# Rebalancing the VectorE and GpSimd shares of the low-part weight split, with naming and layout edits in the expert gating, expert output and scatter code

A Trainium2 kernel in raw Bass, reviewed for correctness before it was run.

## The reference

~~~python
import math
import jax, jax.numpy as jnp
from jax import lax
import numpy as np
D_MODEL = 1024
BATCH = 1
SEQ = 256
DEPTH = 2
CHUNK = 64
N_HEADS = 16
HEAD_DIM = 64
IDX_HEADS = 8
IDX_DIM = 64
TOPK_MAX = 256
A_QBLOCK = 64
B_QBLOCK = 128
ROPE_THETA = 10000.0
D_FF = 2816
N_EXPERTS = 8
TOP_K = 2
RMS_EPS = 1e-6
kernel_name = "yoco_dsa_fox_moe_trunk"
def rms_norm(x, g):
    xf = x.astype(jnp.float32)
    y = xf * lax.rsqrt(jnp.mean(xf * xf, axis=-1, keepdims=True) + RMS_EPS)
    return (y * g.astype(jnp.float32)).astype(x.dtype)
def rope_tables(seq_len, dim):
    pos = jnp.arange(seq_len, dtype=jnp.float32)
    inv_freq = 1.0 / (ROPE_THETA ** (jnp.arange(0, dim, 2, dtype=jnp.float32) / dim))
    ang = pos[:, None] * inv_freq[None, :]
    return jnp.cos(ang), jnp.sin(ang)
def apply_rope(x, cos, sin):
    half = x.shape[-1] // 2
    c = cos[None, :, None, :].astype(x.dtype)
    s = sin[None, :, None, :].astype(x.dtype)
    x1, x2 = x[..., :half], x[..., half:]
    return jnp.concatenate([x1 * c - x2 * s, x2 * c + x1 * s], axis=-1)
def to_blocks(a, qb):
    b, s = a.shape[0], a.shape[1]
    return a.reshape(b, s // qb, qb, *a.shape[2:]).swapaxes(0, 1)
def from_blocks(a):
    a = a.swapaxes(0, 1)
    return a.reshape(a.shape[0], a.shape[1] * a.shape[2], *a.shape[3:])
def swiglu(x, w_gate_up, w_down):
    gu = x @ w_gate_up
    g, u = jnp.split(gu, 2, axis=-1)
    return (jax.nn.silu(g) * u) @ w_down
def moe_swiglu(x, w_router, w_gate_up, w_down):
    logits = (x @ w_router).astype(jnp.float32)
    top_vals, top_idx = lax.top_k(logits, TOP_K)
    gates = jax.nn.softmax(top_vals, axis=-1)
    combine = jnp.sum(jax.nn.one_hot(top_idx, N_EXPERTS, dtype=jnp.float32)
                      * gates[..., None], axis=-2).astype(x.dtype)
    out = jnp.zeros_like(x)
    for e in range(N_EXPERTS):
        out = out + combine[..., e:e + 1] * swiglu(x, w_gate_up[e], w_down[e])
    return out
def mixer_a(hn, w_in, w_out, cos, sin):
    B, S, _ = hn.shape
    hd = N_HEADS * HEAD_DIM
    splits = [hd, 2 * hd, 3 * hd, 3 * hd + IDX_HEADS * IDX_DIM,
              3 * hd + IDX_HEADS * IDX_DIM + IDX_DIM]
    p = hn @ w_in
    q, k, v, qi, ki, wi = jnp.split(p, splits, axis=-1)
    q = apply_rope(q.reshape(B, S, N_HEADS, HEAD_DIM), cos, sin)
    k = apply_rope(k.reshape(B, S, N_HEADS, HEAD_DIM), cos, sin)
    v = v.reshape(B, S, N_HEADS, HEAD_DIM)
    qi = apply_rope(qi.reshape(B, S, IDX_HEADS, IDX_DIM), cos, sin)
    ki = apply_rope(ki[:, :, None, :], cos, sin)[:, :, 0, :]
    wi = wi * (IDX_HEADS ** -0.5)
    k_sel = min(TOPK_MAX, S // 4)
    scale = HEAD_DIM ** -0.5
    key_pos = jnp.arange(S)
    def block(args):
        qb, qib, wib, b0 = args
        t = b0 * A_QBLOCK + jnp.arange(A_QBLOCK)
        limit = (t // CHUNK + 1) * CHUNK
        visible = key_pos[None, :] < limit[:, None]
        sc = jnp.einsum('bqhd,bsd->bqhs', qib, ki).astype(jnp.float32)
        idx_score = jnp.einsum('bqhs,bqh->bqs', jax.nn.relu(sc), wib.astype(jnp.float32))
        idx_score = jnp.where(visible[None], idx_score, -jnp.inf)
        _, sel = lax.top_k(idx_score, k_sel)
        valid = sel < limit[None, :, None]
        kg = jax.vmap(lambda a, i: a[i])(k, sel)
        vg = jax.vmap(lambda a, i: a[i])(v, sel)
        logits = jnp.einsum('bqhd,bqkhd->bqhk', qb, kg).astype(jnp.float32) * scale
        logits = jnp.where(valid[:, :, None, :], logits, -jnp.inf)
        probs = jax.nn.softmax(logits, axis=-1).astype(qb.dtype)
        return jnp.einsum('bqhk,bqkhd->bqhd', probs, vg)
    nb = S // A_QBLOCK
    o = lax.map(block, (to_blocks(q, A_QBLOCK), to_blocks(qi, A_QBLOCK),
                        to_blocks(wi, A_QBLOCK), jnp.arange(nb)))
    o = from_blocks(o).reshape(B, S, N_HEADS * HEAD_DIM)
    return o @ w_out
def shared_kv(h, g, w_kv, b_f):
    B, S, _ = h.shape
    hd = N_HEADS * HEAD_DIM
    hn = rms_norm(h, g)
    p = hn @ w_kv
    k, v, f_logit = jnp.split(p, [hd, 2 * hd], axis=-1)
    k = k.reshape(B, S, N_HEADS, HEAD_DIM)
    v = v.reshape(B, S, N_HEADS, HEAD_DIM)
    log_f = jax.nn.log_sigmoid(f_logit.astype(jnp.float32) + b_f.astype(jnp.float32))
    cum_log_f = jnp.cumsum(log_f, axis=1)
    return k, v, cum_log_f
def mixer_b(hn, w_q, w_out, k, v, cum_log_f):
    B, S, _ = hn.shape
    q = (hn @ w_q).reshape(B, S, N_HEADS, HEAD_DIM)
    scale = HEAD_DIM ** -0.5
    f_keys = cum_log_f.transpose(0, 2, 1)
    key_pos = jnp.arange(S)
    def block(args):
        qb, fq, b0 = args
        t = b0 * B_QBLOCK + jnp.arange(B_QBLOCK)
        causal = key_pos[None, :] <= t[:, None]
        logits = jnp.einsum('bqhd,bshd->bhqs', qb, k).astype(jnp.float32) * scale
        logits = logits + fq.transpose(0, 2, 1)[..., None] - f_keys[:, :, None, :]
        logits = jnp.where(causal[None, None], logits, -jnp.inf)
        probs = jax.nn.softmax(logits, axis=-1).astype(qb.dtype)
        return jnp.einsum('bhqs,bshd->bqhd', probs, v)
    nb = S // B_QBLOCK
    o = lax.map(block, (to_blocks(q, B_QBLOCK), to_blocks(cum_log_f, B_QBLOCK),
                        jnp.arange(nb)))
    o = from_blocks(o).reshape(B, S, N_HEADS * HEAD_DIM)
    return o @ w_out
def setup_inputs(seed: int = 0) -> dict:
    key = jax.random.key(seed)
    ks = jax.random.split(key, 20)
    n_a = DEPTH // 2
    n_b = DEPTH - n_a
    n_dense = (DEPTH + 1) // 2
    n_moe = DEPTH // 2
    hd = N_HEADS * HEAD_DIM
    a_in_width = 3 * hd + IDX_HEADS * IDX_DIM + IDX_DIM + IDX_HEADS
    out_scale = (2.0 * DEPTH) ** -0.5
    def w(k, shape, fan_in, extra=1.0):
        return jax.random.normal(k, shape, jnp.float32) * (fan_in ** -0.5) * extra
    def gain(k, shape):
        return 1.0 + 0.02 * jax.random.normal(k, shape, jnp.float32)
    return {
        "x": jax.random.normal(ks[0], (BATCH, SEQ, D_MODEL), jnp.float32),
        "a_norm": gain(ks[1], (n_a, D_MODEL)),
        "a_w_in": w(ks[2], (n_a, D_MODEL, a_in_width), D_MODEL),
        "a_w_out": w(ks[3], (n_a, hd, D_MODEL), hd, out_scale),
        "kv_norm": gain(ks[4], (D_MODEL,)),
        "w_kv": w(ks[5], (D_MODEL, 2 * hd + N_HEADS), D_MODEL),
        "b_f": 3.0 + 0.5 * jax.random.normal(ks[6], (N_HEADS,), jnp.float32),
        "b_norm": gain(ks[7], (n_b, D_MODEL)),
        "b_w_q": w(ks[8], (n_b, D_MODEL, hd), D_MODEL),
        "b_w_out": w(ks[9], (n_b, hd, D_MODEL), hd, out_scale),
        "ffn_norm": gain(ks[10], (DEPTH, D_MODEL)),
        "dense_w_gate_up": w(ks[11], (n_dense, D_MODEL, 2 * D_FF), D_MODEL),
        "dense_w_down": w(ks[12], (n_dense, D_FF, D_MODEL), D_FF, out_scale),
        "moe_router": w(ks[13], (n_moe, D_MODEL, N_EXPERTS), D_MODEL),
        "moe_w_gate_up": w(ks[14], (n_moe, N_EXPERTS, D_MODEL, 2 * D_FF), D_MODEL),
        "moe_w_down": w(ks[15], (n_moe, N_EXPERTS, D_FF, D_MODEL), D_FF, out_scale),
        "final_norm": gain(ks[16], (D_MODEL,)),
    }
def reference(x, a_norm, a_w_in, a_w_out, kv_norm, w_kv, b_f, b_norm, b_w_q,
              b_w_out, ffn_norm, dense_w_gate_up, dense_w_down, moe_router,
              moe_w_gate_up, moe_w_down, final_norm):
    S = x.shape[1]
    n_a = DEPTH // 2
    cos, sin = rope_tables(S, HEAD_DIM)
    h = x
    k_sh = v_sh = f_sh = None
    for i in range(DEPTH):
        if i < n_a:
            h = h + mixer_a(rms_norm(h, a_norm[i]), a_w_in[i], a_w_out[i], cos, sin)
        else:
            if i == n_a:
                k_sh, v_sh, f_sh = shared_kv(h, kv_norm, w_kv, b_f)
            j = i - n_a
            h = h + mixer_b(rms_norm(h, b_norm[j]), b_w_q[j], b_w_out[j], k_sh, v_sh, f_sh)
        hn = rms_norm(h, ffn_norm[i])
        if i % 2 == 0:
            h = h + swiglu(hn, dense_w_gate_up[i // 2], dense_w_down[i // 2])
        else:
            h = h + moe_swiglu(hn, moe_router[i // 2], moe_w_gate_up[i // 2], moe_w_down[i // 2])
    return rms_norm(h, final_norm)
_drawn_inputs = setup_inputs
def setup_inputs(seed=0):
    import zlib
    import numpy as np
    out = dict(_drawn_inputs(seed))
    spreads = {}
    factors = {'kv_norm': 3.601, 'b_norm': 8.0, 'final_norm': 2.862}
    for name, (base, spread) in spreads.items():
        noise = np.random.default_rng([zlib.crc32(name.encode()), seed]).standard_normal(out[name].shape)
        drawn = base * np.exp(spread * noise) if base else spread * noise
        out[name] = __import__('jax').numpy.asarray(drawn.astype(out[name].dtype))
    for name, factor in factors.items():
        out[name] = (out[name] * factor).astype(out[name].dtype)
    return out
~~~

## The kernel before

This version passed the check below.

Parts that the change does not touch are left out, as marked.

~~~python
from contextlib import ExitStack
import numpy as np
import concourse.bass as bass
from concourse import mybir
F32 = mybir.dt.float32
F32R = mybir.dt.float32r
I32 = mybir.dt.int32
ALU = mybir.AluOpType
ACT = mybir.ActivationFunctionType
AX_X = mybir.AxisListType.X
P = 128
SEQ = 256
D = 1024
HEADS = 16
HD = 64
IDX_HEADS = 8
F = 2816
EXPERTS = 8
CHUNK = 64
TOPK = 64
EPS = 1e-6
T = SEQ // P
KC = D // P
FB = F // 256
HALF = 512
UNIT = 4 * HALF
A_TAIL = HD + IDX_HEADS
LOG = P + SEQ
BLOCKS = [
# ... lines 30 to 36 left out
WIDTH = {"tail_a": A_TAIL, "tail_f": HEADS, "router": EXPERTS}
B_A, B_OUT_A, B_Q, B_KV, B_OUT_B, B_ROUTER = range(0, 8), range(8, 10), range(10, 12), range(12, 17), range(17, 19), 19
B_FORGET = B_KV[2]
SPREAD_BEHIND = {B_OUT_A[-1]: 2, B_Q[-1]: 4, B_OUT_B[-1]: 6}
NORM_BEHIND = {B_OUT_A[-1]: 1, B_OUT_B[-1]: 3}
BEFORE_ATTENTION = (B_A[-1], B_KV[-1])
BEFORE_ROUTING = (B_OUT_B[-1], B_ROUTER)
SPREAD_A, SPREAD_B = 1, 5
FFN_UNITS = 3 * FB
# ... lines 46 to 48 left out
DENSE_U = first_unit(9) + 2
PRE = first_unit(B_ROUTER) + 1
MOE_UNITS = EXPERTS * FFN_UNITS
RING_PRE = 6
RING = 11
SPLIT = 3
TURN_LAG, PV_LAG, OUT_LAG, SPREAD_LAG = 1, 2, 2, 4
STEPS = HEADS + SPREAD_LAG
AHEAD = 3
ROUTE_EXP, ROUTE_CHOSEN, ROUTE_STEPS = 5, 9, 17
ZEROED = 4
PICKS_TURN = 3
NEG = -1e30
TAKEN = -3e38
def unit_words(u):
    for b, (kind, _) in enumerate(BLOCKS):
        if kind in WIDTH and first_unit(b) == u:
            return KC * WIDTH[kind]
    return UNIT
def gate_up_unit(b, half):
    return 3 * b - (1 if b else 0) + half
def down_unit(b, blocks=FB):
    return 3 * b + (4 if b < blocks - 1 else 2)
def expert_unit(n, what, half=0):
    second, n = divmod(n, EXPERTS * FB)
    at = gate_up_unit(n, half) if what == "gate_up" else down_unit(n, EXPERTS * FB)
    return second * MOE_UNITS + at
def dve_part(words):
    return (words * 21 // 32) // 8 * 8
class Count:
    def __init__(self, sem, n=0):
        self.sem, self.n = sem, n
    def by(self, instruction, k=1):
        instruction.then_inc(self.sem, k)
        self.n = self.n + k
        return self.n
def trunk(nc, x, pre_stream, moe_stream, gain_cols, final_norm, b_f, consts, out):
    with ExitStack() as ctx:
        def sb(name, shape, dt=F32):
            return ctx.enter_context(nc.sbuf_tensor(name, shape, dt))
        def sem(name):
            return ctx.enter_context(nc.semaphore(name))
        raw = sb("raw", [P, RING * UNIT])
        w_hi = sb("w_hi", [P, SPLIT, UNIT], F32R)
        w_lo = sb("w_lo", [P, SPLIT, UNIT], F32R)
        x_hi = sb("x_hi", [P, KC, SEQ], F32R)
        x_lo = sb("x_lo", [P, KC, SEQ], F32R)
        hid_hi = sb("hid_hi", [P, 2, 2, SEQ], F32R)
        hid_lo = sb("hid_lo", [P, 2, 2, SEQ], F32R)
        y_hi = sb("y_hi", [P, D], F32R)
        y_lo = sb("y_lo", [P, D], F32R)
        pickT = sb("pickT", [P, SEQ], F32R)
        h = sb("h", [P, T, D])
        xhat = sb("xhat", [P, T, D])
        scratch = sb("scratch", [P, 2304])
        cst = sb("cst", [P, 5 * P + LOG + 4 * HD])
# ... lines 105 to 110 left out
        ps = ctx.enter_context(nc.psum_tensor("ps", [P, 8, HALF], F32))
# ... lines 112 to 137 left out
        tailT = by_column[:, 0:SEQ]
        neg_fT = by_column[0:HEADS // 2, :].rearrange("p (o t) -> p o t", o=2)
        at = [0]
        def part(n):
# ... lines 142 to 191 left out
        def raw_slot(u):
# ... lines 193 to 196 left out
            return s, (sum(1 for v in range(PRE) if v % RING_PRE == s)) + m // RING + 1
        def raw_at(s, words):
            return raw[:, s * UNIT:s * UNIT + words]
        def words_of(u):
            return unit_words(u) if u < PRE else UNIT
        SPREAD = [0, None, 1, 3, 2, None, 4]
# ... lines 203 to 212 left out
        TURNING = [b for b, (kind, _) in enumerate(BLOCKS) if kind.startswith(("rope", "copy", "tail_a"))]
        ROPING = [b for b, (kind, _) in enumerate(BLOCKS) if kind.startswith(("rope", "tail_a"))]
        TURNED = T * len(TURNING)
# ... lines 216 to 238 left out
        TAILS = [b for b, (kind, _) in enumerate(BLOCKS) if kind in WIDTH]
# ... lines 240 to 253 left out
        def _(sp):
            sp.dma_start(ident, consts[:, 0:P]).then_inc(ident_landed, 16)
            sp.dma_start(h[:, :, :], x[0].rearrange("(t p) d -> p t d", p=P)).then_inc(x_landed, 16)
            def load(u):
                words = words_of(u)
                s, _ = raw_slot(u)
                src = pre_stream[u, :, 0:words] if u < PRE else moe_stream[u - PRE, :, :]
                sp.dma_start(raw_at(s, words), src).then_inc(landed[s], 16)
            def split_done(n):
                sp.wait_ge(lo_made_dve, n)
# ... lines 264 to 295 left out
        def _(act):
            def hi(u):
# ... lines 298 to 300 left out
                if u >= SPLIT:
                    act.wait_ge(used, u - (SPLIT - 1))
                nc.scalar.activation(w_hi[:, u % SPLIT, 0:words], raw_at(s, words), ACT.Copy).then_inc(hi_made, 1)
            fetched = [0]
            def fetch_table(function):
# ... lines 306 to 410 left out
            def forget_rows():
                act.wait_ge(f_out, 2)
                act.dma_start(kT[HD:HD + 1, 0, :, :], neg_fT[:, 0, :]).then_inc(f_landed, 16)
                act.dma_start(kT[0:1, 1, :, :], neg_fT[:, 1, :]).then_inc(f_landed, 16)
            def attention(k):
                for n in range(STEPS):
# ... lines 417 to 481 left out
            for t in range(T):
                nc.scalar.activation(r_exp[:, t, :], r_in[:, t, 0:EXPERTS], ACT.Exp, bias=r_neg[:, t:t + 1]).then_inc(route_exp, 1)
            for b in BEFORE_ROUTING:
                use(units_of(b)[-1])
# ... lines 486 to 511 left out
            def expert(it, e, last):
                for b in range(2, FB if last else FB + 2):
# ... lines 514 to 518 left out
                    if b == PICKS_TURN:
                        act.wait_ge(block_turned, it * 2 + (TURNED + e + 1))
                        nc.scalar.activation(pickT[:, :], ps[:, 4 + n % 2, 0:256], ACT.Copy)
                        nc.scalar.activation(slot_gate, ps[:, 4 + n % 2, 256:257], ACT.Copy).then_inc(turned_out, 1)
                    silu_moe(it, n)
                    split_behind(it, expert_unit(n, "gate_up", 1), last)
# ... lines 525 to 530 left out
            def y_out_of_psum(it, e):
                moe_used(act, it, expert_unit(FB * e + FB - 1, "down"))
                act.wait_ge(turned_out, it * 2 + (TURNED + e + 1))
                for c in range(2):
                    nc.scalar.activation(y_hi[:, c * HALF:(c + 1) * HALF], ps[:, c, :], ACT.Copy,
                                         scale=slot_gate).then_inc(evict_act, 1)
            def experts(second):
                e0, n0, m0 = EXPERTS * second, EXPERTS * FB * second, MOE_UNITS * second
# ... lines 539 to 553 left out
                expert(0, e0 + EXPERTS - 2, False)
                expert(0, e0 + EXPERTS - 1, True)
            experts(0)
            with act.If(act.value_load(flag[0:1, 0:1], min_val=0, max_val=1) > 0):
# ... lines 558 to 562 left out
        def _(dve):
            def lo(u):
                words = words_of(u)
                s, _ = raw_slot(u)
                n = dve_part(words)
                dve.wait_ge(hi_made, u + 1)
                nc.vector.tensor_tensor(w_lo[:, u % SPLIT, 0:n], raw_at(s, n), w_hi[:, u % SPLIT, 0:n].bitcast(F32),
                                        ALU.subtract).then_inc(lo_made_dve, 1)
            def norm(n):
                c = 2 * n
                dve.wait_ge(squares, 2 * (n + 1))
                nc.vector.tensor_scalar(ms[:, c:c + 2], ssq[:, c:c + 2], 1.0 / D, EPS, ALU.mult, ALU.add).then_inc(mean_made, 1)
                dve.wait_ge(std_made, n + 1)
                nc.vector.reciprocal(rstd[:, c:c + 2], std[:, c:c + 2]).then_inc(rstd_made, 1)
                dve.wait_ge(rstd_made, n + 1)
                if n == 3:
                    for t in range(T):
                        nc.vector.tensor_scalar(xhat[:, t, :], h[:, t, :], rstd[:, c + t:c + t + 1], None,
                                                ALU.mult).then_inc(xhat_made, 1)
            def spread(s, rounds=range(KC // 2)):
                for j in rounds:
                    for c in chunks_of(s, j):
# ... lines 585 to 587 left out
                        hi_part = x_hi[:, c, :].bitcast(F32)
                        if g is None:
                            ins = nc.vector.tensor_tensor(x_lo[:, c, :], src, hi_part, ALU.subtract)
                        else:
                            ins = nc.vector.scalar_tensor_tensor(x_lo[:, c, :], src, gains[:, g * KC + c:g * KC + c + 1],
                                                                 hi_part, ALU.mult, ALU.subtract)
                        ins.then_inc(spread_lo, 1)
            f_steps = Count(f_step)
            def rope(b):
                kind, _ = BLOCKS[b]
                heads = 1 if kind == "tail_a" else 8
                for t in range(T):
# ... lines 600 to 604 left out
                    if kind == "tail_a":
                        nc.vector.tensor_scalar(wi[:, t, :], ps[:, bank_of(b, t), HD:A_TAIL], rstd_of(b, t),
                                                IDX_HEADS ** -0.5, ALU.mult, ALU.mult).then_inc(rope_cos, 1)
                    s = sin[:, t, :].rearrange("p (j d) -> p j d", j=2)
                    nc.vector.scalar_tensor_tensor(
                        stage[:, t, 0:heads * HD].rearrange("p (h n) -> p h n", n=HD),
                        ps[:, bank_of(b, t), 0:heads * HD].rearrange("p (h n) -> p h n", n=HD), rstd_of(b, t),
                        cos[:, t, :].unsqueeze(1).to_broadcast([P, heads, HD]), ALU.mult, ALU.mult).then_inc(rope_cos, 1)
                    for j in range(2):
                        ins = nc.vector.scalar_tensor_tensor(w[:, :, j, :], src[:, :, 1 - j, :], rstd_of(b, t),
                                                             s[:, j:j + 1, :].to_broadcast([P, heads, HD // 2]),
                                                             ALU.mult, ALU.mult)
                        ins.then_inc(rope_cos if j == 0 else evict_dve, 1)
            def forget():
                b = B_FORGET
                for t in range(T):
                    block_ready(dve, b, t)
                    nc.vector.scalar_tensor_tensor(fz[:, t, :], ps[:, bank_of(b, t), 0:HEADS], rstd_of(b, t), bf_rows[:, :],
                                                   ALU.mult, ALU.add).then_inc(evict_dve, 1)
                dve.wait_ge(evict_dve, evict_of(b, T - 1)[1])
                zf = fz.rearrange("p t n -> p (t n)")
                f_steps.by(nc.vector.scalar_tensor_tensor(fa[:, :], zf, -1.0, zf, ALU.mult, ALU.max))
                f_steps.by(nc.vector.tensor_scalar(f_tok.rearrange("p t n -> p (t n)"), zf, 0.0, None, ALU.min))
            def forget_sum():
                dve.wait_ge(f_ln, 1)
                dve.wait_ge(f_step, 2)
                f_steps.by(nc.vector.tensor_tensor(lf[:, :], f_tok.rearrange("p t n -> p (t n)"), fl[:, :], ALU.subtract))
            def forget_out():
                dve.wait_ge(f_cum, 1)
                nc.vector.tensor_copy(f_tok.rearrange("p t n -> p (t n)"), ps[:, 6, 0:2 * HEADS]).then_inc(f_out, 1)
                nc.vector.tensor_scalar(neg_fT, ps[0:HEADS // 2, 7, :].rearrange("c (o t) -> c o t", o=2), -1.0, None, ALU.mult).then_inc(f_out, 1)
            def after_block(b):
                kind, c = BLOCKS[b]
                if b in ROPING:
                    rope(b)
                elif kind == "res":
                    for t in range(T):
                        block_ready(dve, b, t)
                        cols = h[:, t, c * HALF:(c + 1) * HALF]
                        nc.vector.tensor_tensor(cols, ps[:, bank_of(b, t), :], cols, ALU.add).then_inc(evict_dve, 1)
                elif kind == "tail_f":
                    forget()
                elif kind == "router":
                    for t in range(T):
                        block_ready(dve, b, t)
                        nc.vector.tensor_scalar(r_in[:, t, 0:EXPERTS], ps[:, bank_of(b, t), 0:EXPERTS], rstd_of(b, t), None,
                                                ALU.mult).then_inc(evict_dve, 1)
            scores = Count(score_step)
            spans = ((slice(0, P), slice(0, P)), (slice(P, LOG), slice(2 * P, LOG)))
            def add_scores():
                for i in range(IDX_HEADS):
                    dve.wait_ge(relu_done, i + 1)
                    if i:
                        dve.wait_ge(score_step, scores.n)
                    for t, (cols, _) in enumerate(spans):
                        if i == 0:
                            scores.by(nc.vector.tensor_scalar(score[:, cols], relu[:, 0, cols], wi[:, t, 0:1], None, ALU.mult))
                        else:
                            scores.by(nc.vector.scalar_tensor_tensor(score[:, cols], relu[:, i % 2, cols], wi[:, t, i:i + 1],
                                                                     score[:, cols], ALU.mult, ALU.add))
                dve.wait_ge(score_step, scores.n)
                for t, (_, own) in enumerate(spans):
# ... lines 667 to 676 left out
            def blocks(bs):
                for b in bs:
# ... lines 679 to 693 left out
                    if b == 6:
                        assert rounds[0] * 8 == TOPK
                        nc.vector.tensor_scalar(masks[:, :], score[:, :], TAKEN / 2, NEG, ALU.is_gt, ALU.mult).then_inc(mask_made, 1)
                    after_block(b)
                    if s:
# ... lines 699 to 703 left out
            def attention(k):
                for n in range(STEPS):
                    if n < HEADS:
                        g = k * HEADS + n
                        dve.wait_ge(logits_done, g + 1)
                        if n >= 2:
                            dve.wait_ge(exp_done, 2 * (g - 1))
                        for t, cols in ((0, slice(0, P)), (1, slice(P, LOG))):
                            src, dst = ps[:, n % 2, cols], logit[:, n % 2, cols]
                            add = (masks if k == 0 else causal)[:, cols]
# ... lines 714 to 717 left out
                        if k == 0:
                            nc.vector.tensor_scalar(neg_max[:, two], row_max[:, two], -1.0, None, ALU.mult).then_inc(masked, 1)
                        else:
                            steps.by(nc.vector.tensor_tensor(full_max[:, two], row_max[:, two], f_tok[:, :, n], ALU.add))
# ... lines 722 to 724 left out
                    if 0 <= m < HEADS:
# ... lines 726 to 731 left out
                        for t in range(T):
                            nc.vector.tensor_scalar(xhat[:, t, m * HD:(m + 1) * HD], ps[:, 6 + m % 2, t * HD:(t + 1) * HD],
                                                    row_inv[:, 2 * m + t:2 * m + t + 1], None, ALU.mult).then_inc(head_out, 1)
                    if n == HEADS + 2:
                        lo(units_of(BEFORE_ATTENTION[k])[-1] + AHEAD)
# ... lines 737 to 750 left out
            for b in range(FB + 1):
# ... lines 752 to 758 left out
                if b < FB:
                    lo(DENSE_U + gate_up_unit(b, 1) + AHEAD)
                    for t in range(T):
# ... lines 762 to 764 left out
                        nc.vector.scalar_tensor_tensor(hid[:, t, :], ps[:, gate_bank(b, t), 256:512], rstd[:, 2 + t:3 + t], silu[:, t, :],
                                                       ALU.mult, ALU.mult).then_inc(hid_done, 1)
                if 1 <= b < FB - 1:
                    lo(DENSE_U + down_unit(b - 1) + AHEAD)
            lo(DENSE_U + down_unit(FB - 2) + AHEAD)
            for c in range(2):
# ... lines 771 to 774 left out
                for t in range(T):
                    cols = h[:, t, c * HALF:(c + 1) * HALF]
                    nc.vector.tensor_tensor(cols, ps[:, 2 * t + c, :], cols, ALU.add).then_inc(added, 1)
            spread(3)
# ... lines 779 to 781 left out
            blocks(B_KV)
            dve.wait_ge(f_out, 2)
            attention(1)
            blocks(B_OUT_B)
            route = Count(route_step)
            def link(ins):
                route.by(ins)
                dve.wait_ge(route_step, route.n)
            nc.vector.memset(r_in[:, :, EXPERTS:14], TAKEN).then_inc(route_step, 1)
            nc.vector.memset(r_rep[:, :, :], TAKEN).then_inc(route_step, 1)
            route.n = 2
# ... lines 793 to 797 left out
            dve.wait_ge(route_step, route.n)
            link(nc.vector.tensor_scalar(r_neg, r_top[:, :, 0], -1.0, None, ALU.mult))
            assert route.n == ROUTE_EXP
            link(nc.vector.tensor_copy(r_rep[:, :, 0:2], r_top[:, :, 0:2]))
            for t in range(T):
                route.by(nc.vector.match_replace(r_out[:, t, :], r_rep[:, t, :], r_in[:, t, :], -TAKEN))
            dve.wait_ge(route_step, route.n)
            link(nc.vector.tensor_scalar(chosen, r_out[:, :, 0:EXPERTS], -TAKEN / 2, None, ALU.is_gt))
            assert route.n == ROUTE_CHOSEN
            dve.wait_ge(route_exp, 2)
            link(nc.vector.tensor_tensor(gate, r_exp, chosen, ALU.mult))
            link(nc.vector.tensor_reduce(r_den, gate, AX_X, ALU.add))
            link(nc.vector.reciprocal(r_inv, r_den))
            for t in range(T):
                route.by(nc.vector.tensor_scalar(gate[:, t, :], gate[:, t, :], r_inv[:, t:t + 1], None, ALU.mult))
            dve.wait_ge(route_step, route.n)
            dve.wait_ge(route_cum, 1)
            link(nc.vector.tensor_copy(slot, ps[:, 6, 0:16].rearrange("p (t n) -> p t n", t=T)))
            def lo_moe(it, m):
                s = m % RING
                n = dve_part(UNIT)
                i = (PRE + m) % SPLIT
                dve.wait_ge(hi_made, it * 66 + (PRE + m + 1))
                nc.vector.tensor_tensor(w_lo[:, i, 0:n], raw_at(s, n), w_hi[:, i, 0:n].bitcast(F32),
                                        ALU.subtract).then_inc(lo_made_dve, 1)
            def column(table, t, it, e):
                e = e % EXPERTS
                if isinstance(it, int):
                    return table[:, t, e + 2 * it:e + 2 * it + 1]
                return table[:, t, bass.ds(it * 2 + e, 1)]
            def pick_tokens(it, e):
                dve.wait_ge(gathered, it * 4 + 2 * e)
                dve.wait_ge(block_turned, it * 2 + (TURNED + e))
                for t in range(T):
                    ins = nc.vector.tensor_scalar(pick[:, t, :], iota1, column(slot, t, it, e), column(chosen, t, it, e),
                                                  ALU.is_equal, ALU.mult)
                    ins.then_inc(pick_made, 1)
                now = slice(e % EXPERTS + 2 * it, e % EXPERTS + 2 * it + 1) if isinstance(it, int) else bass.ds(it * 2 + e % EXPERTS, 1)
                nc.vector.tensor_copy(expert_gate, gate[:, :, now]).then_inc(pick_made, 1)
            def tokens_out(it, e, buf):
                for c in range(KC):
                    dve.wait_ge(token_hi, it * (2 * KC) + (KC * e + 4 * (c // 4 + 1)))
                    nc.vector.scalar_tensor_tensor(x_lo[:, c, buf * P:(buf + 1) * P],
                                                   ps[:, 6 + c // 4, (c % 4) * P:(c % 4 + 1) * P],
                                                   gains[:, 4 * KC + c:4 * KC + c + 1],
                                                   x_hi[:, c, buf * P:(buf + 1) * P].bitcast(F32),
                                                   ALU.mult, ALU.subtract).then_inc(token_lo, 1)
            def hid_moe(it, n):
                dve.wait_ge(silu_done, it * (2 * FB) + (T * FB + n + 1))
                dve.wait_ge(hid_turned, it * (2 * FB) + (FB + n - 1))
                nc.vector.tensor_tensor(hid[:, n % 2, :], ps[:, 2 + n % 2, 256:512], silu[:, n % 2, :], ALU.mult).then_inc(hid_done, 1)
            def hid_lo_moe(it, n):
                dve.wait_ge(hid_hi_made, it * (2 * FB) + (FB + n + 1))
                nc.vector.tensor_tensor(hid_lo[:, n % 2, :, 0:P],
                                        ps[:, 4 + n % 2, 0:256].rearrange("p (c n) -> p c n", c=2),
                                        hid_hi[:, n % 2, :, 0:P].bitcast(F32), ALU.subtract).then_inc(hid_lo_made, 1)
            def split_behind(it, m, last):
                if not last or m + AHEAD < MOE_UNITS * (m // MOE_UNITS + 1):
                    lo_moe(it, m + AHEAD)
            def expert(it, e, last):
                for b in range(2, FB if last else FB + 2):
                    n = FB * e + b
                    hid_lo_moe(it, n - 1)
                    split_behind(it, expert_unit(n, "gate_up", 0), last)
                    if b == 4 and not last:
                        pick_tokens(it, e + 1)
                    if b == 7 and not last:
                        tokens_out(it, e + 1, (e + 1) % 2)
                    hid_moe(it, n)
                    if b == FB + 1:
                        add_experts(it, e, (0, 1))
                    split_behind(it, expert_unit(n, "gate_up", 1), last)
                    if b == FB + 1:
                        add_experts(it, e, (2, 3))
                    if b == FB:
                        y_out_of_psum(it, e)
                    split_behind(it, expert_unit(n - 1, "down"), last)
                if last:
                    hid_lo_moe(it, FB * e + FB - 1)
                    y_out_of_psum(it, e)
                    add_experts(it, e)
            def y_out_of_psum(it, e):
                for c in range(2):
                    dve.wait_ge(evict_act, it * 4 + (n_act + 2 * e + c + 1))
                    nc.vector.scalar_tensor_tensor(y_lo[:, c * HALF:(c + 1) * HALF], ps[:, c, :], slot_gate, y_hi[:, c * HALF:(c + 1) * HALF].bitcast(F32),
                                                   ALU.mult, ALU.subtract).then_inc(evict_dve, 1)
            def add_experts(it, e, quarters=range(4)):
                for q in quarters:
                    t, c = q // 2, q % 2
                    dve.wait_ge(scattered, it * 8 + (4 * e + q + 1))
                    cols = h[:, t, c * HALF:(c + 1) * HALF]
                    nc.vector.tensor_tensor(cols, ps[:, 6 + q % 2, :], cols, ALU.add).then_inc(added, 1)
            def overflow_flag():
                dve.wait_ge(route_cum, 2)
                link(nc.vector.tensor_reduce(r_most, ps[:, 3, 0:8], AX_X, ALU.max))
                link(nc.vector.tensor_scalar(flag[:, :], r_most, float(P), None, ALU.is_gt))
                assert route.n == ROUTE_STEPS
            def experts(second):
                e0, n0, m0 = EXPERTS * second, EXPERTS * FB * second, MOE_UNITS * second
                if second:
                    dve.wait_ge(pick_made, (T + 1) * EXPERTS)
                    nc.vector.tensor_scalar(slot, slot, -float(P), None, ALU.add).then_inc(shifted, 1)
                    dve.wait_ge(shifted, 1)
                    for m in range(m0, m0 + AHEAD):
                        lo_moe(0, m)
                pick_tokens(0, e0)
                if not second:
                    overflow_flag()
                    for b in BEFORE_ROUTING:
                        lo(units_of(b)[-1] + AHEAD)
                tokens_out(0, e0, 0)
                lo_moe(0, m0 + AHEAD)
# ... lines 910 to 915 left out
                lo_moe(0, m0 + AHEAD + 4)
                with dve.Fori(0, EXPERTS // 2 - 1) as it:
                    for p in range(2):
                        expert(it, e0 + p, False)
                expert(0, e0 + EXPERTS - 2, False)
                expert(0, e0 + EXPERTS - 1, True)
            experts(0)
            with dve.If(dve.value_load(flag[0:1, 0:1], min_val=0, max_val=1) > 0):
# ... lines 924 to 927 left out
            for t in range(T):
                nc.vector.scalar_tensor_tensor(xhat[:, t, :], h[:, t, :], rstd[:, 8 + t:9 + t], fin_gain,
                                               ALU.mult, ALU.mult).then_inc(out_made, 1)
        @block.gpsimd
        def _(pool):
            def lo_part(i, s, words):
                n = dve_part(words)
                nc.gpsimd.tensor_tensor(w_lo[:, i, n:words], raw[:, s * UNIT + n:s * UNIT + words],
                                        w_hi[:, i, n:words].bitcast(F32), ALU.subtract).then_inc(lo_made_pool, 1)
            def lo(u):
                pool.wait_ge(hi_made, u + 1)
# ... lines 939 to 986 left out
        def _(pe):
# ... lines 988 to 995 left out
            def spread(s, rounds=range(KC // 2)):
                src = xhat if s in (SPREAD_A, SPREAD_B) else h
                for j in rounds:
# ... lines 999 to 1012 left out
                    mm.then_inc(spread_turned, 1)
            def project_tail(b, s=None):
                width = WIDTH[BLOCKS[b][0]]
                wh, wl = split_of(units_of(b)[0])
# ... lines 1017 to 1024 left out
                for t in range(T):
                    pe.transpose(ps[:, bank_of(b, t), 0:width], tailT[0:width, t * P:(t + 1) * P],
                                 ident[0:width, 0:width]).then_inc((tile0_done, used)[t], 1)
            def project(b, s=None):
                if b in TAILS:
                    return project_tail(b, s)
# ... lines 1031 to 1073 left out
            def index():
                pe.wait_ge(turned_out, turn_no(1, T - 1))
                pe.wait_ge(zeroed, ZEROED)
                for i in range(IDX_HEADS):
# ... lines 1078 to 1080 left out
                    pe.matmul(ps[:, bank, 0:P], qiT[:, c, 0:P], key[:, 0:P], start=True, stop=True)
                    pe.matmul(ps[:, bank, P:LOG], qiT[:, c, P:SEQ], key, start=True, stop=True).then_inc(index_done, 1)
            def attention(k):
                for n in range(STEPS):
# ... lines 1085 to 1104 left out
                    if 0 <= m < HEADS:
# ... lines 1106 to 1115 left out
                        pe.matmul(ps[:, bank, HD:2 * HD], probT[:, m % 2, 2 * P:LOG], val[:, 1, cols],
                                  start=False, stop=True).then_inc(pv_done, 1)
                    if spread_round(n) is not None:
                        spread((SPREAD_A, SPREAD_B)[k], [spread_round(n)])
# ... lines 1120 to 1195 left out
            pe.wait_ge(route_step, ROUTE_CHOSEN)
            pe.matmul(ps[:, 6, 0:8], upper, chosen[:, 0, :], start=True, stop=True)
            pe.matmul(ps[:, 6, 8:16], ones, chosen[:, 0, :], start=True, stop=False)
            pe.matmul(ps[:, 6, 8:16], upper, chosen[:, 1, :], start=False, stop=True).then_inc(route_cum, 1)
            pe.matmul(ps[:, 3, 0:8], ones, chosen[:, 0, :], start=True, stop=False)
            pe.matmul(ps[:, 3, 0:8], ones, chosen[:, 1, :], start=False, stop=True).then_inc(route_cum, 1)
            pe.wait_ge(xhat_made, T)
            def split_of_moe(it, m):
# ... lines 1204 to 1207 left out
            def gather(it, e):
                pe.wait_ge(pick_made, it * 2 * (T + 1) + (T + 1) * (e + 1))
                if e >= 1:
                    pe.wait_ge(added, it * 8 + 4 * e)
# ... lines 1212 to 1217 left out
            def gate_up(it, n, i):
# ... lines 1219 to 1221 left out
                buf = n // FB % 2
                toks = slice(buf * P, (buf + 1) * P)
                for k in range(4):
                    c = 4 * i + k
                    mm = mm3(ps[:, 2 + n % 2, :], x_hi[:, c, toks], x_lo[:, c, toks],
                             wh[:, k * HALF:(k + 1) * HALF], wl[:, k * HALF:(k + 1) * HALF], c == 0, c == KC - 1)
                mm.then_inc(used, 1)
            def turn_hid(it, n):
# ... lines 1230 to 1236 left out
            def down(it, n):
                pe.wait_ge(hid_lo_made, it * (2 * FB) + (FB + n + 1))
                b = n % FB
                if b == 0:
                    pe.wait_ge(evict_dve, it * 4 + (n_dve + 2 * (n // FB)))
                wh, wl = split_of_moe(it, expert_unit(n, "down"))
                for c in range(2):
                    for k in range(2):
                        cols = slice(k * D + c * HALF, k * D + (c + 1) * HALF)
                        mm = mm3(ps[:, c, :], hid_hi[:, n % 2, k, 0:P], hid_lo[:, n % 2, k, 0:P],
                                 wh[:, cols], wl[:, cols], b == 0 and k == 0, b == FB - 1 and k == 1)
                mm.then_inc(used, 1)
            def turn_pick(it, e):
                pe.wait_ge(hid_lo_made, it * (2 * FB) + (FB + FB * e + PICKS_TURN - 1))
                bank = 4 + (FB * e + PICKS_TURN) % 2
                for t in range(T):
                    pe.transpose(ps[:, bank, t * P:(t + 1) * P], pick[:, t, :], ident)
                for t in range(T):
                    mm = pe.matmul(ps[:, bank, SEQ:SEQ + 1], pick[:, t, :], expert_gate[:, t:t + 1], start=(t == 0), stop=(t == T - 1))
                mm.then_inc(block_turned, 1)
            def scatter(it, e, last, quarters=range(4)):
                pe.wait_ge(evict_dve, it * 4 + (n_dve + 2 * (e + 1)))
                pe.wait_ge(turned_out, it * 2 + (TURNED + e + 1))
                pe.wait_ge(token_lo, it * (2 * KC) + KC * (e + (1 if last else 2)))
                for q in quarters:
                    t, c = q // 2, q % 2
                    if q >= 2:
                        pe.wait_ge(added, it * 8 + (4 + 4 * e + q - 1))
                    pe.matmul(ps[:, 6 + q % 2, :], pickT[:, t * P:(t + 1) * P], y_hi[:, c * HALF:(c + 1) * HALF],
                              start=True, stop=False)
                    pe.matmul(ps[:, 6 + q % 2, :], pickT[:, t * P:(t + 1) * P], y_lo[:, c * HALF:(c + 1) * HALF], start=False, stop=True).then_inc(scattered, 1)
            def expert(it, e, last):
                for b in range(2, FB if last else FB + 2):
                    n = FB * e + b
                    if b == FB:
                        pe.wait_ge(token_lo, it * (2 * KC) + KC * (e + 2))
                    gate_up(it, n, 0)
                    turn_hid(it, n - 1)
                    if b == PICKS_TURN:
                        turn_pick(it, e)
                    gate_up(it, n, 1)
                    if b == FB + 1:
                        scatter(it, e, last, (0, 1))
                    down(it, n - 1)
                    if b == FB + 1:
                        scatter(it, e, last, (2, 3))
                    if b == 6 and not last:
                        gather(it, e + 1)
                if last:
                    turn_hid(it, FB * e + FB - 1)
                    down(it, FB * e + FB - 1)
                    scatter(it, e, last)
            def experts(second):
                e0, n0 = EXPERTS * second, EXPERTS * FB * second
                gather(0, e0)
                pe.wait_ge(token_lo, KC * e0 + KC // 2)
                gate_up(0, n0, 0)
                pe.wait_ge(token_lo, KC * (e0 + 1))
# ... lines 1295 to 1298 left out
                down(0, n0)
                with pe.Fori(0, EXPERTS // 2 - 1) as it:
                    for p in range(2):
                        expert(it, e0 + p, False)
                expert(0, e0 + EXPERTS - 2, False)
                expert(0, e0 + EXPERTS - 1, True)
            experts(0)
            with pe.If(pe.value_load(flag[0:1, 0:1], min_val=0, max_val=1) > 0):
                experts(1)
def constants():
    row, col = np.arange(P)[:, None], np.arange(P)[None, :]
    upper = (row <= col).astype(np.float32)
    chunks = np.where(col // CHUNK <= row // CHUNK, 0.0, NEG)
# ... lines 1312 to 1314 left out
    inv_freq = (np.float32(1.0) / (np.float32(10000.0) ** (np.arange(0, HD, 2, dtype=np.float32) / np.float32(HD)))).astype(np.float32)
    ang = pos[:, None] * inv_freq[None, :]
    cos, sin = np.cos(ang), np.sin(ang)
    by_tile = lambda a: a.reshape(T, P, HD).transpose(1, 0, 2).reshape(P, T * HD)
# ... lines 1319 to 1321 left out
def kernel(x, a_norm, a_w_in, a_w_out, kv_norm, w_kv, b_f, b_norm, b_w_q, b_w_out, ffn_norm, dense_w_gate_up,
# ... lines 1323 to 1325 left out
    def block_units(w, c):
        part = np.asarray(w)[:, c * HALF:(c + 1) * HALF]
        return list(part.reshape(2, 4, P, HALF).transpose(0, 2, 1, 3).reshape(2, P, UNIT))
    def tail_unit(w):
        n = w.shape[1]
# ... lines 1331 to 1340 left out
    hd = HEADS * HD
    q, k, v, qi = 0, hd // HALF, 2 * hd // HALF, 3 * hd // HALF
    units = tail_unit(w_in[:, 3 * hd + HALF:]) + block_units(w_in, qi)
    for c in (q, q + 1, k, k + 1, v, v + 1):
        units += block_units(w_in, c)
# ... lines 1346 to 1372 left out
    aps = {n: nc.dram_tensor(n, a.shape, F32, kind="ExternalInput").ap() for n, a in arrays.items()}
    out = nc.dram_tensor("out", (1, SEQ, D), F32, kind="ExternalOutput").ap()
# ... lines 1375 to 1377 left out
~~~

## The change

Every streamed weight unit is split into a float32r high part, made on ScalarE, and a low part, whose columns are divided between VectorE and GpSimd. The change moves that division from 21/32 to 22/32, so VectorE takes slightly more columns and GpSimd, the slower engine per element, takes fewer. The rest tidies long lines: named slices for the output columns and token ranges, and an explicit branch for the column index of the expert gate.

~~~diff
--- before.py
+++ after.py
@@ -73,9 +73,9 @@
     second, n = divmod(n, EXPERTS * FB)
     at = gate_up_unit(n, half) if what == "gate_up" else down_unit(n, EXPERTS * FB)
     return second * MOE_UNITS + at
 def dve_part(words):
-    return (words * 21 // 32) // 8 * 8
+    return (words * 22 // 32) // 8 * 8
 class Count:
     def __init__(self, sem, n=0):
         self.sem, self.n = sem, n
     def by(self, instruction, k=1):
@@ -631,9 +631,10 @@
                 f_steps.by(nc.vector.tensor_tensor(lf[:, :], f_tok.rearrange("p t n -> p (t n)"), fl[:, :], ALU.subtract))
             def forget_out():
                 dve.wait_ge(f_cum, 1)
                 nc.vector.tensor_copy(f_tok.rearrange("p t n -> p (t n)"), ps[:, 6, 0:2 * HEADS]).then_inc(f_out, 1)
-                nc.vector.tensor_scalar(neg_fT, ps[0:HEADS // 2, 7, :].rearrange("c (o t) -> c o t", o=2), -1.0, None, ALU.mult).then_inc(f_out, 1)
+                nc.vector.tensor_scalar(neg_fT, ps[0:HEADS // 2, 7, :].rearrange("c (o t) -> c o t", o=2), -1.0, None,
+                                        ALU.mult).then_inc(f_out, 1)
             def after_block(b):
                 kind, c = BLOCKS[b]
                 if b in ROPING:
                     rope(b)
@@ -831,10 +832,13 @@
                 for t in range(T):
                     ins = nc.vector.tensor_scalar(pick[:, t, :], iota1, column(slot, t, it, e), column(chosen, t, it, e),
                                                   ALU.is_equal, ALU.mult)
                     ins.then_inc(pick_made, 1)
-                now = slice(e % EXPERTS + 2 * it, e % EXPERTS + 2 * it + 1) if isinstance(it, int) else bass.ds(it * 2 + e % EXPERTS, 1)
-                nc.vector.tensor_copy(expert_gate, gate[:, :, now]).then_inc(pick_made, 1)
+                if isinstance(it, int):
+                    column_now = slice(e % EXPERTS + 2 * it, e % EXPERTS + 2 * it + 1)
+                else:
+                    column_now = bass.ds(it * 2 + e % EXPERTS, 1)
+                nc.vector.tensor_copy(expert_gate, gate[:, :, column_now]).then_inc(pick_made, 1)
             def tokens_out(it, e, buf):
                 for c in range(KC):
                     dve.wait_ge(token_hi, it * (2 * KC) + (KC * e + 4 * (c // 4 + 1)))
                     nc.vector.scalar_tensor_tensor(x_lo[:, c, buf * P:(buf + 1) * P],
@@ -878,9 +882,10 @@
                     add_experts(it, e)
             def y_out_of_psum(it, e):
                 for c in range(2):
                     dve.wait_ge(evict_act, it * 4 + (n_act + 2 * e + c + 1))
-                    nc.vector.scalar_tensor_tensor(y_lo[:, c * HALF:(c + 1) * HALF], ps[:, c, :], slot_gate, y_hi[:, c * HALF:(c + 1) * HALF].bitcast(F32),
+                    cols = slice(c * HALF, (c + 1) * HALF)
+                    nc.vector.scalar_tensor_tensor(y_lo[:, cols], ps[:, c, :], slot_gate, y_hi[:, cols].bitcast(F32),
                                                    ALU.mult, ALU.subtract).then_inc(evict_dve, 1)
             def add_experts(it, e, quarters=range(4)):
                 for q in quarters:
                     t, c = q // 2, q % 2
@@ -1261,11 +1266,11 @@
                 for q in quarters:
                     t, c = q // 2, q % 2
                     if q >= 2:
                         pe.wait_ge(added, it * 8 + (4 + 4 * e + q - 1))
-                    pe.matmul(ps[:, 6 + q % 2, :], pickT[:, t * P:(t + 1) * P], y_hi[:, c * HALF:(c + 1) * HALF],
-                              start=True, stop=False)
-                    pe.matmul(ps[:, 6 + q % 2, :], pickT[:, t * P:(t + 1) * P], y_lo[:, c * HALF:(c + 1) * HALF], start=False, stop=True).then_inc(scattered, 1)
+                    toks, cols = slice(t * P, (t + 1) * P), slice(c * HALF, (c + 1) * HALF)
+                    pe.matmul(ps[:, 6 + q % 2, :], pickT[:, toks], y_hi[:, cols], start=True, stop=False)
+                    pe.matmul(ps[:, 6 + q % 2, :], pickT[:, toks], y_lo[:, cols], start=False, stop=True).then_inc(scattered, 1)
             def expert(it, e, last):
                 for b in range(2, FB if last else FB + 2):
                     n = FB * e + b
                     if b == FB:
~~~

## The check

The check is the build for the chip, then a run in the instruction-level simulator with its race detector on. The run must end, and the outputs must be finite and agree with the reference within bounds. The ways it can end:

A. it passes
B. a data race: two accesses to the same memory (SBUF, PSUM or DRAM) that nothing orders, a PSUM bank conflict among them
C. a semaphore race: a wait that different increments can meet, or an increment or clear that is not ordered with a wait and can change what the wait sees
D. deadlock or hang: instructions wait on each other for ever, whether the build finds the cycle, the simulator stops, or the run times out
E. NaN or inf turns up in an output or on the way
F. wrong values: finite, but they differ from the reference by more than the check allows
G. a read of memory that was never written or still holds another tile's data, or an access out of bounds
H. the build refuses the kernel: no space, an operand or instruction that the hardware rules do not allow, or a check of the builder such as low-precision accumulation
I. the chip stops the program with an error

## The review, before the run

**The split boundary.** `dve_part(words)` is the only function whose value changes.
- For a full unit of 2048 words it goes from 1344 to 1408, and GpSimd's part goes from 704 to 640.
- For the tails: 576 words go from 376 to 392, 128 words from 80 to 88, and 64 words stay at 40.
- Both parts stay non-empty and the boundary stays a multiple of 8 words.

**Coverage of `w_lo`.** VectorE writes `w_lo[:, u % SPLIT, 0:n]` in `lo`, with `n = dve_part(words)`. `lo_moe` uses `n = dve_part(UNIT)`. GpSimd's `lo_part` calls the same `dve_part(words)` and writes `n:words`. The two ranges therefore still meet exactly, with no gap to read unwritten and no overlap to race on. `words` comes from `words_of(u)` for VectorE in the first phase; GpSimd's callers are mostly left out. If they passed the right width at 21/32, they pass it at 22/32.

**Ordering around `w_lo`, `w_hi` and `raw`.** Both engines wait on `hi_made`. ScalarE makes a high part only after `act.wait_ge(used, u - (SPLIT - 1))`, so the slot's old readers are finished before either engine overwrites its low part. Each engine increments its own semaphore, `lo_made_dve` or `lo_made_pool`, once per unit. The change moves neither a wait nor an increment. The trip stride of `it * 66` is two experts of 33 units and does not depend on the boundary.

**Readers that might wait for only one engine.** TensorE's `split_of` and `split_of_moe`, and the rest of `split_done` in the SP program, are not fully shown. Suppose a reader waited for VectorE first and for GpSimd only at the chunk holding the boundary. In a 2048-word unit of 512-word chunks, 1344 and 1408 both lie in chunk 2. In the 576-word tail of 72-word chunks, both 376 and 392 lie in chunk 5. In the 128-word tail the boundary moves from the start of chunk 5 to its middle, so a finer wait would still have to cover chunk 5. `project_tail` takes both halves from one `split_of(units_of(b)[0])` call. A hard-coded 1344 in an unshown line is the remaining worry. It deserves the least trust, but nothing shown suggests it.

**`expert_gate`.** `column_now` holds the same slice or `bass.ds(it * 2 + e % EXPERTS, 1)` as `now` did, and does not shadow the function `column`. `pick_made` still rises by T + 1 = 3 per expert, matching `(T + 1) * (e + 1)` in `gather`. The overwrite stays behind `dve.wait_ge(block_turned, it * 2 + (TURNED + e))`, which follows the previous expert's `turn_pick`.

**`y_out_of_psum`.** `cols` is the same slice for `y_lo` and `y_hi`, local to the function. The wait on `evict_act` and the increment of `evict_dve` are unchanged. `slot_gate` is next rewritten after the following `turn_pick`, which waits on a `hid_lo_made` value that VectorE reaches only after this read.

**`scatter`.** `toks` and `cols` reproduce the old operands. The first matmul keeps `start=True, stop=False` and the second keeps `start=False, stop=True` with the `scattered` increment. The `added` wait for quarters 2 and 3 is intact, so banks 6 and 7 are reused as before.

**`forget_out`.** This is only a line break.

**Numerics.** The moved columns undergo the same subtraction of the high part from raw and are written to the same float32r dtype. At most, a rounding difference between the two engines would touch low parts, far below any likely bound. A flipped top-k choice from that is remote.

**Build rules and hang.** Shapes of output and inputs agree, fp32 alignment holds, both SBUF inputs start at partition 0, and GpSimd touches no PSUM here. Instruction counts are identical, so no wait can become unreachable. Only durations move, and the data dependences rest on semaphores, not on timing.

Chances: A 94%, B 1.5%, C 1%, D 0.5%, E 0.3%, F 1.5%, G 0.7%, H 0.4%, I 0.1%.

Forecast: A

## The result

The version passed the check.

## Which parts matter

Each of these was run through the same check:

- the change without its part at lines 635 to 635 (from `nc.vector.tensor_scalar(neg_fT, ps[0:HEADS // 2, 7, :].rearrange("c (o`) of the kernel before: passed the check
- the change without its part at lines 835 to 836 (from `now = slice(e % EXPERTS + 2 * it, e % EXPERTS + 2 * it + 1) if isinsta`) of the kernel before: passed the check
- the change without its part at lines 1265 to 1267 (from `pe.matmul(ps[:, 6 + q % 2, :], pickT[:, t * P:(t + 1) * P], y_hi[:, c `) of the kernel before: passed the check

## Why

The one value the change alters is the result of `dve_part`. The other edits name or rename old expressions, spell out a branch or break a long line.

**Coverage of `w_lo`.** For a full unit of 2048 words the boundary moves from 1344 to 1408. VectorE writes `w_lo[:, u % SPLIT, 0:n]`, and GpSimd writes `w_lo[:, i, n:words]` in `lo_part`. Both take `n` from `dve_part`, so for the same `words` the ranges meet without gap or overlap.

Suppose one side had kept 1344 as a literal. With VectorE at 1344 and GpSimd at 1408, the 64 words between would go unwritten. The simulator fills unwritten memory with NaN, and those words feed matmuls. With the two swapped, both engines would write words 1344 to 1408 with nothing ordering them. Neither slip was run.

**Order around the split.** Both engines wait on `hi_made`, as in `dve.wait_ge(hi_made, u + 1)` and `pool.wait_ge(hi_made, u + 1)`. In `hi`, from unit `SPLIT` on, ScalarE makes a high part only after `act.wait_ge(used, u - (SPLIT - 1))`, so the matmuls that read the slot before are done. Each engine still posts one increment per unit, to `lo_made_dve` and `lo_made_pool`. The loop stride `it * 66` counts two experts of 33 units, whatever the boundary is.

**`expert_gate`.** `pick_tokens` posts two picks and one copy, so `pick_made` rises by 3 per expert, which matches `(T + 1) * (e + 1)` in `gather`. The copy for expert e + 1 follows a `block_turned` wait that needs `turn_pick` of expert e to have finished its matmuls on `expert_gate`. `column_now` selects the same column as `now`. Had the new variable been called `column`, it would have become a local name in `pick_tokens`, and the earlier call `column(slot, t, it, e)` would fail while the kernel is built (not run).

**`y_out_of_psum`.** `cols` is the same 512-word slice for `y_lo` and for `y_hi`, and its length matches the 512 words of PSUM bank `c`. The wait on `evict_act` and the increment of `evict_dve` stand as before.

**`scatter`.** `toks` steps by 128 and `cols` by 512, as the old operands did. The pair keeps `start=True, stop=False` and then `start=False, stop=True`. A `start=True` on the second matmul would have overwritten the high part's product with the low part's (not run). The `added` wait for `q >= 2` still protects banks 6 and 7.

**What the runs decide.** Three parts were taken back one at a time: `neg_fT`, `now` and the scatter matmuls. Each run passed, so each old form also passes the check with the rest of the change. All three runs and the full change use 22/32; the kernel before used 21/32 and passed.

**What they do not settle.**
- No run takes back `dve_part` or `y_out_of_psum` alone.
- `experts(1)` runs only when the flag exceeds 0, and no result shown says whether the inputs take that branch. The edited functions of the expert code (`pick_tokens`, `y_out_of_psum`, `scatter`) and `dve_part` serve that path too.
- The check reports no time, so any gain from the new share is unproved.

## On a chip

The pass does not show that the new share is faster: the Trainium skill's page "SBUF — State Buffer" says a VectorE instruction with two SBUF inputs contends with a GpSimd instruction that reads SBUF, and the one that starts first holds the shared port pair for its whole instruction. Both subtractions of the split are of that kind in the code, so their overlap on a chip has to be measured. Nothing shown says whether the two engines round the float32r low part alike on the chip.

## The review in hindsight

The review was right. The deciding step was to look up the shown users of the changed function instead of judging the new ratio: "The two ranges therefore still meet exactly, with no gap to read unwritten and no overlap to race on." One function for both writers rules out both the overlap and the gap, as long as they pass it the same `words`.

It then checked the quieter risk, a reader that waits for only one engine's share, by locating the old and new boundary in the same chunk for each unit width whose boundary moves (chunk 2 of a full unit, chunk 5 of the 576-word and 128-word tails). It kept a hard-coded 1344 as the least trusted place. The pass speaks against that.

Its count of 3 increments of `pick_made` per expert and its remark that `column_now` does not shadow `column` closed the gating edit. The run with that part taken back also passed, as did those for `neg_fT` and for the scatter. The review could have added that a pass may leave the `experts(1)` branch unexercised.

## What to carry to other kernels

When a change moves the point at which two engines divide a buffer, find every place that computes that point and confirm that all of them call the same function with the same width; then check that no reader waits for only one engine's share. Work out the boundary for every unit width, because rounding treats the small ones differently: here 64 words stay at 40 while 2048 go from 1344 to 1408. For edits that only name a slice, compare bounds, start and stop flags, waits and increments with the old line, and look for a new name that hides a function. A pass of the check shows agreement within its bounds on the paths and inputs that ran, not that the new balance is faster.
